# A change to a kernel

A Trainium2 kernel in Tile. Each change is traced through the code before it is run; then its result is given, and at the end why.

## The inputs

From the reference program:

~~~python
D_MODEL = 1024
BATCH = 1
SEQ = 2048
DEPTH = 1
DEC_BATCH = 8
DEC_SEQ = 8
PAST_LEN = 16384
PAGE_SIZE = 128
MIX_DIM = 2 * D_MODEL
CONV_WIDTH = 4
SSD_DIM = D_MODEL
SSD_HEADDIM = 64
SSD_HEADS = SSD_DIM // SSD_HEADDIM
SSD_GROUPS = 4
SSD_HPG = SSD_HEADS // SSD_GROUPS
SSD_STATE = 128
SSD_CONV_DIM = SSD_DIM + 2 * SSD_GROUPS * SSD_STATE
SSD_CHUNK = 128
LRU_DIM = D_MODEL // 2
LRU_BLOCKS = 8
LRU_BLOCK_DIM = LRU_DIM // LRU_BLOCKS
LRU_C = 8.0
S5_DIM = D_MODEL // 2
S5_GROUP = 16
S5_NGROUPS = S5_DIM // S5_GROUP
S5_STATE = 64
EPS = 1e-6
OFF_XBC = SSD_DIM
OFF_DT = OFF_XBC + SSD_CONV_DIM
OFF_LRU = OFF_DT + SSD_HEADS
OFF_LRU_G = OFF_LRU + LRU_DIM
OFF_S5 = OFF_LRU_G + LRU_DIM
OFF_S5_G = OFF_S5 + S5_DIM
IN_DIM = OFF_S5_G + S5_DIM
SPLITS = (OFF_XBC, OFF_DT, OFF_LRU, OFF_LRU_G, OFF_S5, OFF_S5_G)
kernel_name = "hymba_ssd_rglru_s5_step"
_first_inputs = setup_inputs
_narrow_inputs = setup_inputs
~~~

The reference program's inputs, by name, type and shape:

~~~text
x_prompt: float32 [1, 2048, 1024]
x_sample: float32 [8, 8, 1024]
state_ssd: float32 [1, 8, 16, 64, 128]
state_ssd_conv: float32 [1, 8, 3, 2048]
state_lru: float32 [1, 8, 512]
state_lru_conv: float32 [1, 8, 3, 512]
state_s5_re: float32 [1, 8, 32, 64]
state_s5_im: float32 [1, 8, 32, 64]
norm_g: float32 [1, 1024]
w_in: float32 [1, 1024, 5136]
ssd_conv_w: float32 [1, 4, 2048]
ssd_conv_b: float32 [1, 2048]
ssd_dt_bias: float32 [1, 16]
ssd_a_log: float32 [1, 16]
ssd_d: float32 [1, 16]
ssd_norm_g: float32 [1, 1024]
lru_conv_w: float32 [1, 4, 512]
lru_conv_b: float32 [1, 512]
lru_wa: float32 [1, 8, 64, 64]
lru_ba: float32 [1, 512]
lru_wx: float32 [1, 8, 64, 64]
lru_bx: float32 [1, 512]
lru_lambda: float32 [1, 512]
s5_lambda_re: float32 [1, 32, 64]
s5_lambda_im: float32 [1, 32, 64]
s5_log_dt: float32 [1, 32]
s5_b_re: float32 [1, 32, 64, 16]
s5_b_im: float32 [1, 32, 64, 16]
s5_c_re: float32 [1, 32, 16, 64]
s5_c_im: float32 [1, 32, 16, 64]
s5_d: float32 [1, 512]
s5_glu_w: float32 [1, 512, 512]
s5_glu_b: float32 [1, 512]
w_out: float32 [1, 2048, 1024]
final_norm_g: float32 [1024]
~~~

## The kernel

This version passes the check below. Parts that the changes do not touch are left out, as marked.

~~~python
from contextlib import ExitStack, contextmanager
import concourse.bass as bass
import concourse.tile as tile
from concourse import mybir
from concourse._compat import with_exitstack
from concourse.masks import make_identity
F32 = mybir.dt.float32
F16 = mybir.dt.float16
BF16 = mybir.dt.bfloat16
I32 = mybir.dt.int32
AF = mybir.ActivationFunctionType
ALU = mybir.AluOpType
AX = mybir.AxisListType.X
PSUM = bass.MemoryType.PSUM
DRAM = bass.MemoryType.DRAM
SEQ, DB, DS = 2048, 8, 8
NS = DB * DS
T = SEQ + NS
D = 1024
KD = 8
EPS = 1e-6
SG = 512
SEGS = [(0, SG), (SG, SG), (2 * SG, SG), (3 * SG, SG), (SEQ, NS)]
TT_ = [(i * 128, 128) for i in range(16)] + [(SEQ, NS)]
OFF_DT = 3072
NCH = 16
XSC = 2.0 ** 10
XDT = 1
B_LRU, B_LRUG, B_S5, B_S5G = 24, 28, 32, 36
# ... lines 30 to 39 left out
):
    nc = tc.nc
    V, A, G, P, S = nc.vector, nc.scalar, nc.gpsimd, nc.tensor, nc.sync
    const = ctx.enter_context(tc.tile_pool(name="const", bufs=1))
    dram = ctx.enter_context(tc.tile_pool(name="dram", bufs=1, space=DRAM))
    xpool = ctx.enter_context(tc.tile_pool(name="xs", bufs=8))
    wp = ctx.enter_context(tc.tile_pool(name="wp", bufs=6))
    tmp = ctx.enter_context(tc.tile_pool(name="tmp", bufs=2))
    st = ctx.enter_context(tc.tile_pool(name="st", bufs=2))
    pmm = ctx.enter_context(tc.tile_pool(name="pmm", bufs=3, space=PSUM))
# ... lines 50 to 53 left out
    id32 = const.tile([128, 128], F32, name="id32")
# ... lines 55 to 60 left out
    G.affine_select(out=bmask, in_=ones[:NS, :NS].rearrange("p (b t) -> p b t", b=DB), pattern=[[-DS, DB], [0, DS]],
                    compare_op=ALU.is_ge, fill=0.0, base=0, channel_multiplier=1)
    G.affine_select(out=bmask, in_=bmask, pattern=[[DS, DB], [0, DS]],
                    compare_op=ALU.is_ge, fill=0.0, base=DS - 1, channel_multiplier=-1)
    bmf = bmask.rearrange("p b t -> p (b t)")
# ... lines 66 to 68 left out
    A.activation(out=warm, in_=ones[:, 0:1], func=AF.Sqrt)
    cols = const.tile([128, NCOL], F32, name="cols")
    hcols = const.tile([128, NCOL], F32, name="hcols")
    def col(nm, i, src=cols):
        c = COL[nm] + i
        return src[:, c:c + 1]
    def rsqrt_of(out, v, n, scale=1.0, width=1, keep=lambda i: i):
        bufs = 1 if width > 2 else 2
        r0 = tmp.tile([128, width], F32, name="rs0", tag=f"rs0_{width}", bufs=bufs)
        r1 = tmp.tile([128, width], F32, name="rs1", tag=f"rs1_{width}", bufs=bufs)
        keep(A.activation(out=r0[:n], in_=v, func=AF.Sqrt, bias=eps[:n]))
        def rest():
            keep(V.reciprocal(out=r0[:n], in_=r0[:n]))
            keep(V.tensor_tensor(r1[:n], r0[:n], r0[:n], op=ALU.mult))
            keep(V.scalar_tensor_tensor(r1[:n], v, EPS, r1[:n], op0=ALU.add, op1=ALU.mult))
            keep(V.tensor_scalar(r1[:n], r1[:n], -0.5 * scale, 1.5 * scale, op0=ALU.mult, op1=ALU.add))
            keep(V.tensor_tensor(out, r0[:n], r1[:n], op=ALU.mult))
        return rest
    def pow2_bits(out, src, k):
        V.tensor_scalar(out.bitcast(I32), src.bitcast(I32), -1.0, float(k << 23), op0=ALU.mult, op1=ALU.add)
    def exponent(out, src):
        V.tensor_scalar(out, src, 2.0 ** -100, None, op0=ALU.max)
        V.tensor_scalar(out.bitcast(I32), out.bitcast(I32), 0x7F800000, None, op0=ALU.bitwise_and)
    def root_exponent(out, src):
        V.tensor_scalar(out.bitcast(I32), src.bitcast(I32), 0.5, float(4 << 23), op0=ALU.mult, op1=ALU.max)
        V.tensor_scalar(out.bitcast(I32), out.bitcast(I32), 0x7F800000, None, op0=ALU.bitwise_and)
# ... lines 95 to 99 left out
        V.tensor_scalar(k, r, 1.4426950408889634, None, op0=ALU.mult)
        V.tensor_scalar(k, k, 12582912.0, None, op0=ALU.add)
# ... lines 102 to 108 left out
        V.scalar_tensor_tensor(out, p, 1.0, k, op0=ALU.add, op1=ALU.mult)
# ... lines 110 to 115 left out
        V.tensor_scalar(az, u, 2.0, None, op0=ALU.add)
        V.reciprocal(out=az, in_=az)
        V.tensor_tensor(u, u, az, op=ALU.mult)
        V.tensor_tensor(s2, u, u, op=ALU.mult)
# ... lines 120 to 123 left out
        V.scalar_tensor_tensor(u, u, 2.0, az, op0=ALU.mult, op1=ALU.mult)
        V.scalar_tensor_tensor(out, z, 0.0, u, op0=ALU.max, op1=ALU.add)
# ... lines 126 to 132 left out
    def bcast_scales(sq, k0, k1, k2=None, tag="sc", bufs=10, acc=(pss, "s")):
        m = tmp.tile([128, 1], F32, name="sc_m", tag=tag + "_m")
        out = tmp.tile([128, 4], F32, name="sc_out", tag=tag + "_out", bufs=bufs)
        ps = bank(*acc, "ps_sc")[:, 0:1]
        P.matmul(ps, lhsT=ones, rhs=sq, start=True, stop=True)
# ... lines 138 to 144 left out
        V.tensor_tensor(m, m, m, op=ALU.mult)
        return m
    class Block:
        def __init__(self, c0):
            self.done = None
            self.age = 0
            self.left = False
            self.mx = tmp.tile([128, 1], F32, name="w_mx", tag="w_mx", bufs=4)
            self.r = wp.tile([128, KD, 128], F32, name="w32", tag="w32", bufs=2)
            S.dma_start(out=self.r, in_=w_blk[c0])
            self.w = wp.tile([128, 2, KD, 128], F16, name="whl", tag="whl")
            if len(WB) < NMAX:
                V.tensor_reduce(self.mx, self.r.rearrange("p k c -> p (k c)"), axis=AX, op=ALU.max, apply_absolute_value=True)
                squared(self.mx)
            else:
                A.activation(out=self.w[:, 1].bitcast(BF16), in_=self.r, func=AF.Square, accum_out=self.mx)
            if len(WB) < 6:
                self.finish((pss, "s"))
        def finish(self, acc=(pmm, "mm")):
            if self.done is None:
                w = self.w
                su = bcast_scales(self.mx, 204, 244, 243, acc=acc)
                A.activation(out=w[:, 0], in_=self.r, func=AF.Copy, scale=su[:, 0:1])
                V.scalar_tensor_tensor(w[:, 1], self.r, su[:, 0:1], w[:, 0], op0=ALU.mult, op1=ALU.subtract)
                self.done = w, su[:, 1:2], su[:, 2:3]
            return self.done
# ... lines 171 to 185 left out
        for c0 in W_ORDER[len(WB):len(WB) + n]:
# ... lines 187 to 197 left out
        ps = bank(pmm, "mm", "ps_mm")
# ... lines 199 to 203 left out
    def seg_tile(tag, name, s, pool, w=SG, bufs=None, wsmp=NS):
        if s == 4:
            return pool.tile([128, wsmp], F32, name=name + "s", tag=tag + "s", bufs=2 if pool is st else 1)
        return pool.tile([128, w], F32, name=name, tag=tag, bufs=bufs)
    xsm = const.tile([128, 2, KD, NS], F16, name="xsm")
    XH[4], XL[4] = xsm[:, 0], xsm[:, 1]
    XT = {}
    def x_load(s, xp, os=None):
        s0, sn = SEGS[s]
# ... lines 213 to 223 left out
    def x_first(xp):
# ... lines 225 to 228 left out
        def sq(i):
            ss = tmp.tile([128, 1], F32, name="ss2", tag="ss2", bufs=4)
            rs = tmp.tile([128, 1], F32, name="rs2", tag="rs2", bufs=4)
            hl = xp.tile([128, 2, D], F16, name="xhl", tag="xhl", bufs=4)
# ... lines 233 to 238 left out
        def rstd(i):
# ... lines 240 to 243 left out
        def low(i):
            xt, hl, rs = tl[i][:3]
# ... lines 246 to 278 left out
    def x_split(s, xp):
        s0, sn = SEGS[s]
# ... lines 281 to 284 left out
        for o2 in range(0, sn, 256):
            os = [o for o in (o2, o2 + 128) if o < sn]
            m = len(os)
            ss = tmp.tile([128, 2], F32, name="ss2", tag="ss2", bufs=4)
            rs = tmp.tile([128, 2], F32, name="rs2", tag="rs2", bufs=4)
            hls = [xp.tile([128, 2, D], F16, name="xhl", tag="xhl", bufs=4) for _ in os]
            for i, o in enumerate(os):
                xt = XT[s0 + o]
                sq = st.tile([128, D], BF16, name="xsq", tag="yhl", bufs=3)
# ... lines 294 to 296 left out
            for i, o in enumerate(os):
                xt, hl, r = XT[s0 + o], hls[i], rs[:n, i:i + 1]
# ... lines 299 to 309 left out
    class Tail:
        def __init__(self, b):
            self.halo = None
            self.t27 = tails[:, b, :].rearrange("p (a b) -> p a b", b=3)
# ... lines 314 to 325 left out
        A.activation(out=raw[:, 3:SG + 3], in_=ps, func=AF.Copy, scale=un)
# ... lines 327 to 329 left out
    def conv(out, raw, s, w, b):
# ... lines 331 to 334 left out
        else:
            o = out
            tap = [raw[:, j:j + SG] for j in range(4)]
        A.activation(out=o, in_=tap[0], func=AF.Identity, scale=w[0], bias=b)
        for j in range(1, 4):
            V.scalar_tensor_tensor(o, tap[j], w[j], o, op0=ALU.mult, op1=ALU.add)
    def gate(ps, un2, s):
        n = SEGS[s][1]
        th = seg_tile("th", "th", s, st)
        pz = seg_tile("pz", "pz", s, st)
# ... lines 345 to 388 stand in the diff
    SSD_ORD = [(0,), (1,), (2, 4), (3,)]
    dt_all = const.tile([128, 17, 16], F32, name="dt_all")
    nacum = const.tile([128, 17, 16], F32, name="nacum")
    te = const.tile([128, 17, 16], F32, name="te")
    dec = const.tile([128, 16, 16], F32, name="dec")
    decs = const.tile([128, 8, 16], F32, name="decs")
    hd = const.tile([128, 3, 16], F32, name="hd")
# ... lines 396 to 401 stand in the diff
        dtb, nega, dd16 = (hd[:, i, :] for i in range(3))
        exp_acc(nega, nega, [128, 16], tmp, "ex16")
        V.tensor_scalar(nega, nega, -1.0, None, op0=ALU.mult)
        d2 = dd16.rearrange("p (j e) -> p j e", e=2)
        V.tensor_copy(dpair[0:64], d2[0:64, :, 0])
        V.tensor_copy(dpair[64:128], d2[64:128, :, 1])
        w = dp.tile([128, KD, 16], F32, name="wdt")
        S.dma_start(out=w, in_=w_dt)
        mx = tmp.tile([128, 4], F32, name="w_mx", tag="w_mx4")
# ... lines 411 to 413 left out
        A.activation(out=w16[:, :, 0:16], in_=w, func=AF.Copy, scale=su[:, 0:1])
# ... lines 415 to 417 left out
        un = dp.tile([128, 1], F32, name="dtun")
        V.tensor_copy(un, su[:, 1:2])
        DT.update(dtb=dtb, nega=nega, w16=w16, d32=d32, un=un)
    def dt_seg(s):
        w16, d32 = DT["w16"], DT["d32"]
        s0, sn = SEGS[s]
# ... lines 424 to 435 left out
    def dt_finish(dp):
        dtb, nega, d32, un = (DT[x] for x in ("dtb", "nega", "d32", "un"))
        z = dp.tile([128, 17, 16], F32, name="dtz")
        V.tensor_tensor(z, d32[:, :, 0:16], d32[:, :, 16:32], op=ALU.add)
        V.scalar_tensor_tensor(z, z, un, dtb.unsqueeze(1).to_broadcast([128, 17, 16]), op0=ALU.mult, op1=ALU.add)
        softplus(dt_all, z, [128, 17, 16], dp, "spd")
        V.tensor_tensor(z, dt_all, nega.unsqueeze(1).to_broadcast([128, 17, 16]), op=ALU.mult)
        return z
    def dt_sums(dp, dta):
        tri = dp.tile([128, 128], F32, name="tri")
# ... lines 446 to 452 stand in the diff
        flat = dta[:, 0:16, :].rearrange("p c h -> p (c h)")
        ps = bank(pss, "g", "ps_dt")
        P.matmul(ps[:, 0:256], lhsT=tri, rhs=flat, start=True, stop=True)
        P.matmul(ps[:, 256:512], lhsT=stri, rhs=flat, start=True, stop=True)
        V.tensor_scalar(nacum[:, 0:16, :].rearrange("p c h -> p (c h)"), ps[:, 0:256], -1.0, None, op0=ALU.mult)
        A.activation(out=te[:, 0:16, :].rearrange("p c h -> p (c h)"), in_=ps[:, 256:512], func=AF.Exp)
        ps = bank(pss, "y", "ps_dt")
        P.matmul(ps[:, 0:256], lhsT=ones, rhs=flat, start=True, stop=True)
        A.activation(out=dec.rearrange("p c h -> p (c h)"), in_=ps[:, 0:256], func=AF.Exp)
        dtm = dp.tile([NS, 8, 16], F32, name="dtm", tag="spdu", bufs=1)
        V.tensor_tensor(dtm, dta[:NS, 16, :].unsqueeze(1).to_broadcast([NS, 8, 16]),
                        bmask[:, :, 0].unsqueeze(2).to_broadcast([NS, 8, 16]), op=ALU.mult)
        ps = bank(pss, "s", "ps_dt")
        P.matmul(ps[:NS, 0:16], lhsT=tri_s, rhs=dta[:NS, 16, :], start=True, stop=True)
        P.matmul(ps[:NS, 16:32], lhsT=stri_s, rhs=dta[:NS, 16, :], start=True, stop=True)
        V.tensor_scalar(nacum[:NS, 16, :], ps[:NS, 0:16], -1.0, None, op0=ALU.mult)
        A.activation(out=te[:NS, 16, :], in_=ps[:NS, 16:32], func=AF.Exp)
        ps = bank(pss, "g", "ps_dt")
        P.matmul(ps[:, 0:128], lhsT=ones[:NS, :], rhs=dtm.rearrange("p b h -> p (b h)"), start=True, stop=True)
        A.activation(out=decs.rearrange("p b h -> p (b h)"), in_=ps[:, 0:128], func=AF.Exp)
    def dt_rows(sc):
        at = sc.tile([128, 2, 128], F32, name="at", tag="yg5", bufs=2)
        ps = bank(ptp, "tp", "ps_tp")
        for a in range(2):
            P.transpose(ps[:, a * 128:(a + 1) * 128], nacum[:, 8 * a:8 * a + 8, :].rearrange("p c h -> p (c h)"), id32)
# ... lines 478 to 506 stand in the diff
        tp = bank(ptp, "tp", "ps_tp")
        for j in range(2):
            P.transpose(tp[:n, j * 128:(j + 1) * 128], xs[j][:, q0:q0 + n], id32)
        P.transpose(tp[:n, 256:384], BT[:, q0:q0 + n], id32)
        xdt = sp.tile([128, 4, 64], F32, name="xdt", tag="xdt")
        xw = sp.tile([128, 4, 64], F32, name="xw", tag="xw")
        bs = sp.tile([128, 128], F32, name="bs", tag="bs")
        V.tensor_tensor(xdt[:n], tp[:n, 0:256].rearrange("p (h e) -> p h e", h=4),
                        dt_all[:n, c, 4 * g:4 * g + 4].unsqueeze(2).to_broadcast([n, 4, 64]), op=ALU.mult)
        A.copy(bs[:n], tp[:n, 256:384])
        G.tensor_tensor(xw[:n], xdt[:n], te[:n, c, 4 * g:4 * g + 4].unsqueeze(2).to_broadcast([n, 4, 64]), op=ALU.mult)
        return xdt, xw, bs
    def ssd_chunk(sp, g, xs, BT, CT, c, H):
        q0 = (c * 128) % SG
        bcq = sp.tile([128, 4, 128], F32, name="bcq", tag="bcq")
        S.dma_start(out=bcq, in_=aT[c, 4 * g:4 * g + 4, :].unsqueeze(0).to_broadcast([128, 4, 128]))
        xdt, xw, bs = transposed(sp, xs, BT, q0, 128, g, c)
# ... lines 524 to 530 stand in the diff
                P.matmul(o[h], lhsT=xdt[:, h, :], rhs=m[:, h, :], start=True, stop=(c == 0))
            if c:
                for h in (2 * j, 2 * j + 1):
                    P.matmul(o[h], lhsT=H[:, h, :], rhs=ce[:, h, :], start=False, stop=True)
        ps = bank(pss, "s", "ps_s")
        P.matmul(ps[:, 0:256], lhsT=bs, rhs=xw.rearrange("p h e -> p (h e)"), start=True, stop=True)
        hn = sp.tile([128, 4, 64], F32, name="hst", tag="hst")
# ... lines 538 to 547 left out
    def ssd_sample(sp, g, xs, BT, CT):
        n = NS
        bcq = sp.tile([128, 4, 128], F32, name="bcq", tag="bcq")
        S.dma_start(out=bcq[:, :, :n], in_=aTs[4 * g:4 * g + 4, :].unsqueeze(0).to_broadcast([128, 4, n]))
        hbs = []
        for q in range(2):
            hb = sp.tile([128, 4, 4, 64], F32, name="hb", tag="hb", bufs=2)
            S.dma_start(out=hb, in_=ssd_st[g, :, 4 * q:4 * q + 4])
# ... lines 556 to 562 stand in the diff
                h = 2 * j + e
                P.matmul(yp[64 * e:64 * e + 64, 0:n], lhsT=xdt[:n, h, :], rhs=m[:n, h, :n], start=True, stop=False)
            for b in range(8):
                for e in range(2):
                    h = 2 * j + e
                    P.matmul(yp[64 * e:64 * e + 64, 8 * b:8 * b + 8], lhsT=hbs[b // 4][:, b % 4, h, :],
                             rhs=ce[:, h, 8 * b:8 * b + 8], start=False, stop=(b == 7))
            V.scalar_tensor_tensor(xs[j], xs[j], dpair[:, 2 * g + j:2 * g + j + 1], yp[:, 0:n], op0=ALU.mult, op1=ALU.add)
        for q in range(2):
            hb = hbs[q]
            bm = sp.tile([NS, 4, 128], F32, name="bm", tag="bm", bufs=1)
            G.tensor_tensor(bm, bs[:n].unsqueeze(1).to_broadcast([n, 4, 128]),
                            bmask[:, 4 * q:4 * q + 4, 0].unsqueeze(2).to_broadcast([n, 4, 128]), op=ALU.mult)
            G.tensor_tensor(hb, hb, decs[:, 4 * q:4 * q + 4, 4 * g:4 * g + 4].unsqueeze(3).to_broadcast([128, 4, 4, 64]), op=ALU.mult)
            for i in range(2):
                ps = bank(pss, "s", "ps_s")
                for b in range(2):
                    P.matmul(ps[:, 256 * b:256 * b + 256], lhsT=bm[:, 2 * i + b, :], rhs=xw[:n].rearrange("p h e -> p (h e)"),
                             start=True, stop=True)
# ... lines 582 to 596 stand in the diff
            w, un, _ = ws[i]
            b = blks[i]
            raw = conv_raw(in_proj(w, s), un, s, tls[i], stS[:, b, :])
            if s == 3:
                w_ahead()
            x = seg_tile("xxbc"[i] + str(i % 2), "x", s, sx if i < 2 else sp, SG, 5 if i < 2 else 2)
            conv(x, raw, s, [col("sconv_w", 16 * j + b, hcols) for j in range(4)], col("sconv_b", b, hcols))
            th = seg_tile("th", "th", s, st)
            A.activation(out=th, in_=x, func=AF.Tanh)
            V.scalar_tensor_tensor(x, th, 1.0, x, op0=ALU.add, op1=ALU.mult)
            return x
        def gated(j, s, y):
# ... lines 609 to 624 stand in the diff
            for i in range(4):
                for s in segs:
                    xb[s].append(channels(i, s))
            for s in segs:
                x0, x1, BT, CT = xb[s]
                if s == 4:
                    ssd_sample(sp, g, (x0, x1), BT, CT)
                else:
                    for c in range(4 * s, 4 * s + 4):
                        H = ssd_chunk(sp, g, (x0, x1), BT, CT, c, H)
            if 3 in segs:
                S.dma_start(out=o_ssd_p[g], in_=H)
                done()
# ... lines 638 to 646 stand in the diff
        nl = lp.tile([128, 4], F32, name="nl")
        c = COL["lru_lam"]
        V.tensor_scalar(nl, cols[:, c:c + 4], -1.0, None, op0=ALU.mult)
        softplus(cf, nl, [128, 4], lp, "spl")
# ... lines 651 to 659 left out
    def emit_lru(lp, blocks):
        for b in blocks:
            bd = BD[b]
            wx, wg = WB[B_LRU + b], WB[B_LRUG + b]
            row = Row(8 + b, wg)
# ... lines 665 to 669 left out
            for grp in LRU_ORD:
                L = []
                for s in grp:
# ... lines 673 to 698 left out
                    sq = A.activation(out=vw(a2), in_=av, func=AF.Square)
# ... lines 700 to 706 left out
                for s, t, ti, xr, a, vw in L:
# ... lines 708 to 719 left out
                    else:
                        G.tensor_tensor(ti, ti, t, op=ALU.mult)
                        hs = ti
                        V.tensor_tensor_scan(hs, a, ti, hs_prev[:, SG - 1:SG] if s else 0.0, op0=ALU.mult, op1=ALU.add)
                        hv = hs
                        if s == 3:
                            G.tensor_copy(t9[:, b, 0:1], hs[:, SG - 1:SG])
                    pz = gate(in_proj(wg[0], s), wg[2], s)
                    if s == 3:
# ... lines 729 to 743 stand in the diff
        nch = n // 8
        u = xp.tile([128, 8, 64], F32, name="u5", tag="u5", bufs=2)
        A.activation(out=u[:, :, :nch].rearrange("p j c -> p c j"), in_=in_proj(w[0], s).rearrange("p (c j) -> p c j", j=8),
                     func=AF.Copy, scale=w[1])
        S.dma_start(out=ub[b, :, :, s0 // 8:s0 // 8 + nch], in_=u[:, :, :nch])
    def renorm(w):
        t = tmp.tile([128, 2, 16], F32, name="rn_t", tag="rn_t")
        V.tensor_tensor(t, w, w, op=ALU.mult)
# ... lines 752 to 755 left out
    def s5_consts(sc):
        def s16(name, k=1):
            return sc.tile([128, k, 16] if k > 1 else [128, 16], F32, name=name)
        def scr(name, shape):
            return sc.tile(list(shape), F32, name=name, tag="scr", bufs=2)
# ... lines 761 to 772 left out
        dl, mag, th, kk, t1, t2 = (s16(f"s5_{i}") for i in range(6))
        exp_acc(dl, L[:, 2], [128, 16], tmp, "ex16")
        V.tensor_tensor(mag, lre, dl, op=ALU.mult)
        exp_acc(mag, mag, [128, 16], tmp, "ex16")
        V.tensor_tensor(th, lim, dl, op=ALU.mult)
        V.tensor_scalar(kk, th, 0.15915494309189535, None, op0=ALU.mult)
        V.tensor_scalar(kk, kk, 12582912.0, None, op0=ALU.add)
# ... lines 780 to 787 left out
        A.activation(out=uw[:, 0], in_=t1, func=AF.Sin)
        A.activation(out=uw[:, 1], in_=th, func=AF.Sin)
# ... lines 790 to 808 left out
        V.tensor_tensor(dn, lre, lre, op=ALU.mult)
        V.tensor_tensor(t2, lim, lim, op=ALU.mult)
        V.tensor_tensor(dn, dn, t2, op=ALU.add)
        V.reciprocal(out=dn, in_=dn)
        V.tensor_tensor(t4[0], t1, lre, op=ALU.mult)
        V.tensor_tensor(t4[1], ai, lim, op=ALU.mult)
        V.tensor_tensor(t4[2], ai, lre, op=ALU.mult)
        V.tensor_tensor(t4[3], t1, lim, op=ALU.mult)
# ... lines 817 to 838 left out
    TRS = []
    def s5_tables(sc, b):
# ... lines 841 to 873 left out
        if b < 2:
            TRS.append(sc.tile([128, 8, 8, 16], F32, name="TR5", tag=f"TR5{b}"))
# ... lines 876 to 883 left out
        ps = bank(ptp, "tp", "ps_tp")
# ... lines 885 to 892 left out
        S.dma_start(out=dm.rearrange("h g o -> h (g o)"),
                    in_=s5_d[128 * b:128 * b + 128].unsqueeze(0).to_broadcast([16, 128]))
        G.affine_select(out=dm, in_=dm, pattern=[[0, 8], [1, 16]], compare_op=ALU.is_equal, fill=0.0, base=0, channel_multiplier=-1)
# ... lines 896 to 921 left out
    def s5_load(sc):
        if UQ:
            b, j = UQ.pop(0)
            u2 = sc.tile([128, 2, 264], F32, name="u25", tag="u25", bufs=4)
# ... lines 926 to 929 left out
    def s5_core(sc, b, tabs, gates):
        W, CA, sl, TR = tabs
        h0, vl, sS, mag = (K5[x] for x in ("h0", "vl", "sS", "mag"))
        for j in range(4):
            pj = 4 * b + j
            u2 = U5.pop(0)
# ... lines 936 to 970 left out
                yg = sc.tile([128, 264], F32, name="yg5", tag="yg5", bufs=2)
# ... lines 972 to 981 left out
    def s5_last(sc):
# ... lines 983 to 986 left out
        a8 = [Ap[:, q, :, 8:9].to_broadcast([128, 16, 8]) for q in range(2)]
        cmul(V, fin[:, 0, :, 1:9], fin[:, 1, :, 1:9], h0[:, 0], h0[:, 1], a8[0], a8[1], [tF[:, i] for i in range(4)])
        V.tensor_tensor(fin[:, :, :, 1:9], fin[:, :, :, 1:9], sS, op=ALU.add)
        S.dma_start(out=o_s5, in_=fin)
    ZGATES = [(c0, s) for s in ORD for c0 in ZG[:2]] + [(c0, s) for c0 in ZG[2:] for s in ORD]
    def zgates(n):
        for _ in range(n):
            c0, s = ZGATES.pop(0)
# ... lines 995 to 1010 stand in the diff
        mx = tmp.tile([128, 4], F32, name="w_mx", tag="g_mx")
        V.tensor_reduce(mx[:, 0:1], ysq, axis=AX, op=ALU.max)
        su = bcast_scales(mx[:, 0:1], 204, 254, None, "gl", 3, (ptp, "tp"))
        ys = []
        for b in range(4):
            y = gp.tile([128, 2, 8, 264], F16, name="y5", tag="y5", bufs=4)
# ... lines 1017 to 1019 left out
                r = gp.tile([128, 512], F32, name="y32", tag="y5s", bufs=2)[:, :n]
# ... lines 1021 to 1025 left out
    def glu_gw(gp, mb, yun):
        mx = tmp.tile([128, 4], F32, name="w_mx", tag="g_mx")
        r = st.tile([128, 4, 128], F32, name="gw32", tag="raw", bufs=3)
        S.dma_start(out=r, in_=glu_w[mb])
        w = gp.tile([128, 2, 4, 128], F16, name="gw5", tag="gw5", bufs=1)
        A.activation(out=w[:, 1].bitcast(BF16), in_=r, func=AF.Square, accum_out=mx[:, 0:1])
        su = bcast_scales(mx[:, 0:1], 204, 253, None, "gl", 3, (ptp, "tp"))
        un = tmp.tile([128, 1], F32, name="gw_un", tag="gw_un", bufs=4)
        V.tensor_tensor(un, su[:, 1:2], yun, op=ALU.mult)
        A.activation(out=w[:, 0], in_=r, func=AF.Copy, scale=su[:, 0:1])
        V.scalar_tensor_tensor(w[:, 1], r, su[:, 0:1], w[:, 0], op0=ALU.mult, op1=ALU.subtract)
        return w, un
    def emit_glu(gp, lp, ys, mbs):
# ... lines 1039 to 1045 stand in the diff
                y = gp.tile([128, 8, 64], F32, name="y5s", tag="y5s", bufs=2)[:, :, :nch]
                S.dma_start(out=y, in_=yb[mb, :, :, c0:c0 + nch])
                ps = bank(ptp, "tp", "ps_mm")
                for k in range(4):
                    h, l = (ys[k][:, q, :, c0:c0 + nch] for q in range(2))
# ... lines 1051 to 1053 left out
                th = seg_tile("th", "th", s, st)
                A.activation(out=th, in_=ps[:, :n], func=AF.Tanh, scale=un, bias=col("glu_b", mb, hcols))
                g = seg_tile("lg", "g5", s, lp, bufs=5)
                S.dma_start(out=g, in_=pzb[mb, :, s0:s0 + n])
                V.scalar_tensor_tensor(th.rearrange("p (i c) -> p i c", i=8), th.rearrange("p (i c) -> p i c", i=8), 1.0,
# ... lines 1059 to 1066 stand in the diff
        for k in range(k0, k0 + nk):
            if (k - k0) % 2 == 0:
                wo = xpool.tile([128, 2, 2, D], F16, name="wo", tag="xs")
            tiles.append(wo[:, (k - k0) % 2])
            w = wp.tile([128, D], F32, name="wo32", tag="w32", bufs=2)
            S.dma_start(out=w, in_=w_out[k * 128:(k + 1) * 128, :])
            m = tmp.tile([128, 1], F32, name="o_m", tag="o_m")
            r = tmp.tile([128, 1], F32, name="o_r", tag="o_r", bufs=4)
            ng = col("ssd_norm_g", k) if k < 8 else 1.0
            A.activation(out=tiles[-1][:, 1, :].bitcast(BF16), in_=w, func=AF.Square, scale=ng, accum_out=m)
            root_exponent(m, m)
            pow2_bits(r, m, 204)
            pow2_bits(rb[:, k - k0:k - k0 + 1], r, 254)
            if k < 8:
                V.tensor_scalar(r, r, ng, None, op0=ALU.mult)
            A.activation(out=tiles[-1][:, 0, :], in_=w, func=AF.Copy, scale=r)
            V.scalar_tensor_tensor(tiles[-1][:, 1, :], w, r, tiles[-1][:, 0, :], op0=ALU.mult, op1=ALU.subtract)
        return tiles, rb
    def w_out_scale(tiles, rb, k0):
        nk = len(tiles)
        V.tensor_tensor(rb[:, :nk], rb[:, :nk], rinv[:, k0:k0 + nk], op=ALU.mult)
        m1 = tmp.tile([128, 4], F32, name="w_mx", tag="w_mx4")
        V.tensor_reduce(m1[:, 0:1], rb[:, :nk], axis=AX, op=ALU.max)
        su = bcast_scales(squared(m1[:, 0:1]), 190, 254)
        V.tensor_scalar(rb[:, :nk], rb[:, :nk], su[:, 0:1], None, op0=ALU.mult)
        for k, w in enumerate(tiles):
            V.tensor_scalar(w, w, rb[:, k:k + 1], None, op0=ALU.mult)
        return su[:, 1:2]
    def out_half(tiles, yt, n, o, ps, c):
        nk = len(tiles)
        for k, w in enumerate(tiles):
            h, l = yt[k][0][:, o:o + n], yt[k][1][:, o:o + n]
# ... lines 1099 to 1111 stand in the diff
            ps = bank(pmm, "mm", "ps_o")[:n]
            out_half(tiles, yt, n, o, ps, c)
            V.scalar_tensor_tensor(res[:n, c], ps, un, res[:n, c], op0=ALU.mult, op1=ALU.add)
    def out_sample(tiles, yt, un, res):
        ps = bank(pmm, "mm", "ps_o")
        nk = len(tiles)
        for k, w in enumerate(tiles):
            h, l = (yt[k][q][:, :NS] for q in range(2))
            for i, (y, q) in enumerate(((h, 0), (h, 1), (l, 0))):
                for hf in range(2):
                    P.matmul(ps[64 * hf:64 * hf + NS], lhsT=y, rhs=w[:, q, 512 * hf:512 * hf + 512],
                             start=(k == 0 and i == 0), stop=(k == nk - 1 and i == 2))
        V.scalar_tensor_tensor(res, ps, un, res, op0=ALU.mult, op1=ALU.add)
    def out_res(t0, n):
        res = wp.tile([128, D], F32, name="res", tag="whl")
        S.dma_start(out=res[:n], in_=x[t0:t0 + n])
        return res
# ... lines 1129 to 1132 left out
    def pool(stack, name, side, bufs=1):
        return stack.enter_context(tc.tile_pool(name=name, bufs=bufs, side=side, reuse_waits="tile"))
# ... lines 1135 to 1137 left out
    dp = pool(p0, "dtp", "right")
    x_load(0, xp, [0])
    gbc = xp.tile([128, D], F32, name="gbc", tag="gbc", bufs=1)
    S.dma_start(out=gbc, in_=norm_g.unsqueeze(0).to_broadcast([128, D]))
    x_load(0, xp, [128, 256, 384])
    S.dma_start(out=cols, in_=chan)
    first = x_first(xp)
    V.tensor_scalar(hcols, cols, 0.5, None, op0=ALU.mult)
# ... lines 1146 to 1179 left out
    sc = pool(s5, "s5c", "right")
# ... lines 1181 to 1194 left out
    gp = pool(ga, "glu", "left")
# ... lines 1196 to 1203 left out
    sA, sB = ExitStack(), ExitStack()
    sx = pool(sA, "ssx", "left")
    sp = pool(sB, "ssw", "right", 2)
    for g in range(4):
# ... lines 1208 to 1215 stand in the diff
    for i, (t0, n) in enumerate(TT_):
        s = min(t0 // SG, 4)
        o = t0 - SEGS[s][0]
        P.matmul(ps[:n, i:i + 1], lhsT=sqacc[s][:, o:o + n], rhs=ones[:, 0:1], start=True, stop=True)
    P.matmul(ps[NS:, 16:17], lhsT=sqacc[4], rhs=ones[:, 0:1], start=True, stop=True)
    V.tensor_scalar(ss17, ps[:, 0:17], 1.0 / D, None, op0=ALU.mult)
    rsqrt_of(rstd, ss17, 128, 1.0, 17)()
    S.dma_start(out=o_conv, in_=tails)
    S.dma_start(out=o_lru, in_=t9)
    sA.close()
    ob = pool(oq, "outb", "left")
# ... lines 1227 to 1248 stand in the diff
    pair = ob.tile([128, 2, NS], F32, name="pair")
# ... lines 1250 to 1288 stand in the diff
    A.activation(out=yo, in_=res, func=AF.Square, scale=D ** -0.5, accum_out=ss)
    ps = bank(pss, "g", "ps_q")[:, 0:1]
    P.matmul(ps, lhsT=pair.rearrange("p f t -> p (f t)"), rhs=ss, start=True, stop=True)
    rsqrt_of(rs, ps, 128)()
    V.scalar_tensor_tensor(yo, res, rs, fgs, op0=ALU.mult, op1=ALU.mult)
    for hf in range(2):
        S.dma_start(out=o_y[SEQ:SEQ + NS, 512 * hf:512 * hf + 512], in_=yo[64 * hf:64 * hf + 64])
    oq.close()
def lay_out(i):
# ... lines 1298 to 1305 left out
    bs = [i[n][0].reshape(16, 128, 16).transpose(1, 0, 2).reshape(128, 256) for n in ("s5_b_re", "s5_b_im")]
    cs = [i[n][0].reshape(16, 2, 16, 64).transpose(1, 3, 0, 2).reshape(128, 256) for n in ("s5_c_re", "s5_c_im")]
    hs = [i[n][0].reshape(8, 16, 128).transpose(2, 1, 0).reshape(128, 128) for n in ("state_s5_re", "state_s5_im")]
    rows = lambda a: a.reshape(24, -1, 128).transpose(2, 1, 0).reshape(128, -1)
    st = cat([rows(i["state_ssd_conv"][0]), rows(i["state_lru_conv"][0]),
# ... lines 1311 to 1342 left out
def kernel(**inputs):
# ... lines 1344 to 1350 left out
    for name, a in lay_out({k: _np.asarray(v) for k, v in inputs.items()}).items():
        arrays[f"in_{name}_dram"] = a
        args.append(nc.dram_tensor(f"in_{name}_dram", a.shape, _mybir.dt.from_np(a.dtype), kind="ExternalInput").ap())
    for i, shape in enumerate(OUTS):
        args.append(nc.dram_tensor(f"out_{i}_dram", shape, _mybir.dt.float32, kind="ExternalOutput").ap())
# ... lines 1356 to 1359 left out
~~~

## The check

Each version is built for the chip and then run in the instruction-level simulator with its race detector on. The run must end, and the outputs must be finite and agree with the reference within bounds. A version can fail by a data race, a semaphore race, a deadlock, NaN or inf, wrong values, a read of memory that it has not written, or a refusal by the build. The simulator fills memory that was never written with NaN and refuses most reads of bytes that still belong to an earlier tile. Tile gives a tile its slot at its first write; tiles of one tag take their slots in the order in which the code first writes them, while other ready work may be reordered; a deadlock over slots is found when the kernel is built.

## Change 1, to the kernel above

~~~diff
--- before.py
+++ after.py
@@ -345,44 +345,28 @@
         A.activation(out=th, in_=ps, func=AF.Tanh, scale=un2)
         V.scalar_tensor_tensor(pz, th, 1.0, ps, op0=ALU.add, op1=ALU.mult)
         return pz
-    ysp = dram.tile([16, 128, 2, T], F16, name="ysp")
+    ysp = dram.tile([16, 128, T], F32, name="ysp")
     rinv = const.tile([128, 16], F32, name="rinv")
+    rsc = const.tile([128, 16], F32, name="rsc")
     class Row:
-        def __init__(self, kt, un2, c=1.0):
-            self.kt, self.w, self.c = kt, un2, c
+        def __init__(self, kt, un):
+            self.kt, self.un = kt, un
             self.mx = tmp.tile([128, 5], F32, name="y_mx", tag="y_mx", bufs=6)
-            self.seg = {}
-        @property
-        def un2(self):
-            return self.w[2] if isinstance(self.w, Block) else self.w
-        def add(self, s, g):
-            self.seg[s] = g
-            V.tensor_reduce(self.mx[:, s:s + 1], g, axis=AX, op=ALU.max, apply_absolute_value=True)
-        def squares(self, s, g, out):
-            self.seg[s] = g
-            A.activation(out=out, in_=g, func=AF.Square, accum_out=self.mx[:, s:s + 1])
-        def finish(self, sums=False, keep=None):
+        def add(self, s, g, out):
+            un = self.un[2] if isinstance(self.un, Block) else self.un
+            n = SEGS[s][1]
+            S.dma_start(out=ysp[self.kt, :, SEGS[s][0]:SEGS[s][0] + n], in_=g)
+            A.activation(out=out[:, :n], in_=g, func=AF.Square, scale=un, accum_out=self.mx[:, s:s + 1])
+            if s == 3:
+                self.finish(un)
+        def finish(self, un):
             m = tmp.tile([128, 1], F32, name="y_m", tag="y_m")
-            r = tmp.tile([128, 1], F32, name="y_r", tag="y_r", bufs=3)
-            V.tensor_reduce(m, self.mx, axis=AX, op=ALU.add if sums else ALU.max)
-            ri = rinv[:, self.kt:self.kt + 1]
-            if sums:
-                root_exponent(m, m)
-                pow2_bits(r, m, 204)
-                pow2_bits(ri, r, 254)
-            else:
-                exponent(m, m)
-                pow2_bits(r, m, 268)
-                pow2_bits(ri, r, 254)
-                V.tensor_scalar(ri, ri, self.un2, self.c, op0=ALU.mult, op1=ALU.mult)
-            for s in range(5):
-                s0, n = SEGS[s]
-                g = self.seg[s]
-                hl = keep[:, :, s0:s0 + n] if keep else st.tile([128, 2, SG], F16, name="yhl", tag="yhl", bufs=3)[:, :, :n]
-                A.activation(out=hl[:, 0], in_=g, func=AF.Copy, scale=r)
-                V.scalar_tensor_tensor(hl[:, 1], g, r, hl[:, 0], op0=ALU.mult, op1=ALU.subtract)
-                if not keep:
-                    S.dma_start(out=ysp[self.kt, :, :, s0:s0 + n], in_=hl)
+            r, ri = rsc[:, self.kt:self.kt + 1], rinv[:, self.kt:self.kt + 1]
+            V.tensor_reduce(m, self.mx, axis=AX, op=ALU.add)
+            root_exponent(m, m)
+            pow2_bits(r, m, 204)
+            pow2_bits(ri, r, 254)
+            V.tensor_scalar(r, r, un, None, op0=ALU.mult)
     ORD = [0, 4, 1, 2, 3]
     LRU_ORD = [(0, 4, 1), (2, 3)]
     MIX = [([0], []), ([1], [0, 1]), ([2], [2, 3])]
@@ -396,6 +380,9 @@
     dpair = const.tile([128, 8], F32, name="dpair")
     aT = dram.tile([NCH, 16, 128], F32, name="aT")
     aTs = dram.tile([16, NS], F32, name="aTs")
+    eT = dram.tile([NCH, 16, 128], F32, name="eT")
+    eTs = dram.tile([16, NS], F32, name="eTs")
+    tri_s = const.tile([NS, NS], F32, name="tri_s")
     DT = {}
     def dt_w(dp):
         S.dma_start(out=hd, in_=heads.unsqueeze(0).to_broadcast([128, 3, 16]))
@@ -446,7 +433,6 @@
         G.affine_select(out=tri, in_=ones, pattern=[[1, 128]], compare_op=ALU.is_ge, fill=0.0, base=0, channel_multiplier=-1)
         stri = dp.tile([128, 128], F32, name="stri")
         G.affine_select(out=stri, in_=ones, pattern=[[-1, 128]], compare_op=ALU.is_gt, fill=0.0, base=0, channel_multiplier=1)
-        tri_s = dp.tile([NS, NS], F32, name="tri_s")
         G.tensor_tensor(tri_s, tri[:NS, :NS], bmf, op=ALU.mult)
         stri_s = dp.tile([NS, NS], F32, name="stri_s")
         G.tensor_tensor(stri_s, stri[:NS, :NS], bmf, op=ALU.mult)
@@ -478,29 +464,33 @@
         P.transpose(ps[:16, 256:320], nacum[:NS, 16, :], id32[:NS, :NS])
         V.tensor_scalar(at.rearrange("p a q -> p (a q)"), ps[:, 0:256], -1.0, None, op0=ALU.mult)
         S.dma_start(out=aT.rearrange("(a c) h q -> (c h) a q", a=2), in_=at)
+        et = sc.tile([128, 2, 128], F32, name="et", tag="yg5", bufs=2)
+        A.activation(out=et.rearrange("p a q -> p (a q)"), in_=ps[:, 0:256], func=AF.Exp, scale=-1.0)
+        S.dma_start(out=eT.rearrange("(a c) h q -> (c h) a q", a=2), in_=et)
         ats = sc.tile([16, NS], F32, name="ats", tag="yg5", bufs=2)
         V.tensor_scalar(ats, ps[:16, 256:320], -1.0, None, op0=ALU.mult)
         S.dma_start(out=aTs, in_=ats)
+        ets = sc.tile([16, NS], F32, name="ets", tag="yg5", bufs=2)
+        A.activation(out=ets, in_=ps[:16, 256:320], func=AF.Exp, scale=-1.0)
+        S.dma_start(out=eTs, in_=ets)
     sqacc = {}
     def scores(sp, g, BT, CT, q0, n, bcq, c):
         gp = bank(pss, "g", "ps_g")
         P.matmul(gp[:n, :n], lhsT=BT[:, q0:q0 + n], rhs=CT[:, q0:q0 + n], start=True, stop=True)
         e = sp.tile([128, 4, 128], F32, name="e", tag="e")
-        G.tensor_tensor(e[:n, :, :n], bcq[:n, :, :n], nacum[:n, c, 4 * g:4 * g + 4].unsqueeze(2).to_broadcast([n, 4, n]),
-                        op=ALU.add)
-        G.affine_select(out=e[:n, :, :n], in_=e[:n, :, :n], pattern=[[0, 4], [1, n]], compare_op=ALU.is_ge, fill=-200.0,
-                        base=0, channel_multiplier=-1)
-        A.activation(out=e[:n, :, :n], in_=e[:n, :, :n], func=AF.Exp)
-        gb = gp[:n, :n]
+        gm = sp.tile([128, 128], F32, name="gm", tag="gm")[:n, :n]
+        for h in range(4):
+            A.activation(out=e[:n, h, :n], in_=bcq[:n, h, :n], func=AF.Exp, bias=nacum[:n, c, 4 * g + h:4 * g + h + 1])
         if c == 16:
-            gm = sp.tile([128, 128], F32, name="gm", tag="bs")
-            gb = gm[:n, :n]
-            V.tensor_tensor(gb, gp[:n, :n], bmf, op=ALU.mult)
-        V.tensor_tensor(e[:n, :, :n], e[:n, :, :n], gb.unsqueeze(1).to_broadcast([n, 4, n]), op=ALU.mult)
+            V.tensor_tensor(gm, gp[:n, :n], tri_s, op=ALU.mult)
+        else:
+            A.copy(gm, gp[:n, :n])
+            G.affine_select(out=gm, in_=gm, pattern=[[1, n]], compare_op=ALU.is_ge, fill=0.0, base=0, channel_multiplier=-1)
+        V.scalar_tensor_tensor(e[:n, :, :n], e[:n, :, :n], 1.0, gm.unsqueeze(1).to_broadcast([n, 4, n]), op0=ALU.min, op1=ALU.mult)
         return e
-    def c_decayed(sp, CT, q0, n, bcq):
+    def c_decayed(sp, CT, q0, n, src):
         ce = sp.tile([128, 4, 128], F32, name="ce", tag="ce")
-        A.activation(out=ce[:, :, :n], in_=bcq[:, :, :n], func=AF.Exp)
+        S.dma_start(out=ce[:, :, :n], in_=src.unsqueeze(0).to_broadcast([128, 4, n]))
         G.tensor_tensor(ce[:, :, :n], ce[:, :, :n], CT[:, q0:q0 + n].unsqueeze(1).to_broadcast([128, 4, n]), op=ALU.mult)
         return ce
     def transposed(sp, xs, BT, q0, n, g, c):
@@ -524,7 +514,7 @@
         m = scores(sp, g, BT, CT, q0, 128, bcq, c)
         yp = bank(pss, "y", "ps_y")
         if c:
-            ce = c_decayed(sp, CT, q0, 128, bcq)
+            ce = c_decayed(sp, CT, q0, 128, eT[c, 4 * g:4 * g + 4, :])
         o = [yp[64 * (h % 2):64 * (h % 2) + 64, (h // 2) * 128:(h // 2) * 128 + 128] for h in range(4)]
         for j in range(2):
             for h in (2 * j, 2 * j + 1):
@@ -556,7 +546,7 @@
             hbs.append(hb)
         xdt, xw, bs = transposed(sp, xs, BT, 0, n, g, 16)
         m = scores(sp, g, BT, CT, 0, n, bcq, 16)
-        ce = c_decayed(sp, CT, 0, n, bcq)
+        ce = c_decayed(sp, CT, 0, n, eTs[4 * g:4 * g + 4, :])
         for j in range(2):
             yp = bank(pss, "y", "ps_y")
             for e in range(2):
@@ -582,15 +572,10 @@
                 hv = hb[:, 2 * i:2 * i + 2].rearrange("p b h e -> p (b h e)")
                 V.tensor_tensor(hv, hv, ps, op=ALU.add)
             S.dma_start(out=o_ssd_s[g, :, 4 * q:4 * q + 4], in_=hb)
-    SSD_ROWS = []
-    def ssd_rows(keep=(None, None)):
-        for k in keep:
-            if SSD_ROWS:
-                SSD_ROWS.pop(0).finish(True, k)
     def ssd_group(sx, sp, g, done):
         blks = [2 * g, 2 * g + 1, 8 + g, 12 + g]
         ws = [WB[c0] for c0 in SB(g)]
-        rows = [Row(2 * g + j, None) for j in range(2)]
+        rows = [Row(2 * g + j, unz[:, 2 * g + j:2 * g + j + 1]) for j in range(2)]
         tls = [Tail(b) for b in blks]
         H = None
         def channels(i, s):
@@ -609,16 +594,13 @@
             s0, n = SEGS[s]
             pz = seg_tile("pz", "pz", s, st)
             S.dma_start(out=pz, in_=zb[2 * g + j, :, s0:s0 + n])
-            th = seg_tile("th", "th", s, st)
-            A.activation(out=th, in_=pz, func=AF.Tanh)
-            V.scalar_tensor_tensor(pz, th, 1.0, pz, op0=ALU.add, op1=ALU.mult)
             V.tensor_tensor(y, y, pz, op=ALU.mult)
             if g == 0 and j == 0:
                 sqacc[s] = sx.tile([128, SEGS[s][1]], F32, name="sqacc", tag=f"sqacc{s}", bufs=1)
-                rows[j].squares(s, y, sqacc[s])
+                rows[j].add(s, y, sqacc[s])
             else:
                 sq = seg_tile("th", "sq", s, st)
-                rows[j].squares(s, y, sq)
+                rows[j].add(s, y, sq)
                 G.tensor_tensor(sqacc[s], sqacc[s], sq, op=ALU.add)
         for segs in SSD_ORD:
             xb = {s: [] for s in segs}
@@ -638,9 +620,6 @@
             for j in range(2):
                 for s in segs:
                     gated(j, s, xb[s][j])
-            if 0 in segs:
-                ssd_rows()
-        SSD_ROWS.extend(rows)
     t9 = const.tile([128, 4, 9], F32, name="t9")
     cf = const.tile([128, 4], F32, name="cf")
     def lru_const(lp):
@@ -729,15 +708,15 @@
                         w_ahead()
                     g = seg_tile("lg", "lg", s, lp, bufs=5)
                     V.tensor_tensor(vw(g), vw(pz), hv, op=ALU.mult)
-                    row.add(s, g)
+                    row.add(s, g, pz)
                     if s == 4:
                         hs = hs_prev
-            row.finish()
     ub = dram.tile([4, 128, 8, 264], F32, name="ub")
     yb = dram.tile([4, 128, 8, 264], F32, name="yb")
     pzb = dram.tile([4, 128, T], F32, name="pzb")
     zb = dram.tile([8, 128, T], F32, name="zb")
     un5 = const.tile([128, 4], F32, name="un5")
+    unz = const.tile([128, 8], F32, name="unz")
     ysq = const.tile([128, 32], F32, name="ysq")
     def s5_u(w, b, s, xp):
         s0, n = SEGS[s]
@@ -995,16 +974,11 @@
             w, _, un2 = WB[c0]
             s0, n = SEGS[s]
             ps = in_proj(w, s)
-            if c0 < 8:
-                pz = seg_tile("pz", "pz", s, st)
-                A.activation(out=pz, in_=ps, func=AF.Copy, scale=un2)
-                S.dma_start(out=zb[c0, :, s0:s0 + n], in_=pz)
-            else:
-                b = c0 - B_S5G
-                if s == 0:
-                    V.tensor_copy(un5[:, b:b + 1], un2)
-                pz = gate(ps, un2, s)
-                S.dma_start(out=pzb[b, :, s0:s0 + n], in_=pz)
+            un, dst = (unz[:, c0:c0 + 1], zb[c0]) if c0 < 8 else (un5[:, c0 - B_S5G:c0 - B_S5G + 1], pzb[c0 - B_S5G])
+            if s == 0:
+                V.tensor_scalar(un, un2, 1.0 if c0 < 8 else 0.5, None, op0=ALU.mult)
+            pz = gate(ps, un2, s)
+            S.dma_start(out=dst[:, s0:s0 + n], in_=pz)
             if s == 3:
                 w_ahead()
     def glu_load(gp):
@@ -1039,7 +1013,7 @@
         ys, yun = ys
         for mb in mbs:
             gw, un = glu_gw(gp, mb, yun)
-            row = Row(12 + mb, un5[:, mb:mb + 1], 0.5)
+            row = Row(12 + mb, un5[:, mb:mb + 1])
             for s in range(5):
                 s0, n = SEGS[s]
                 c0, nch = s0 // 8, n // 8
@@ -1059,8 +1033,7 @@
                                        y, op0=ALU.add, op1=ALU.mult)
                 V.tensor_tensor(g.rearrange("p (c i) -> p c i", i=8), g.rearrange("p (c i) -> p c i", i=8),
                                 th.rearrange("p (i c) -> p c i", i=8), op=ALU.mult)
-                row.add(s, g)
-            row.finish()
+                row.add(s, g, th)
     def w_out_rows(k0, nk):
         tiles = []
         rb = tmp.tile([128, 8], F32, name="rb", tag="rb", bufs=3)
@@ -1099,13 +1072,15 @@
             P.matmul(ps, lhsT=h, rhs=w[:, 0, c], start=(k == 0), stop=False)
             P.matmul(ps, lhsT=h, rhs=w[:, 1, c], start=False, stop=False)
             P.matmul(ps, lhsT=l, rhs=w[:, 0, c], start=False, stop=(k == nk - 1))
-    def load_yt(k0, k1, t0, n, pool, tag, bufs=None):
-        out = []
-        for q in range(2):
-            t = pool.tile([128, k1 - k0, SG if tag == "yt1" else 256], F16, name="yt", tag=tag, bufs=bufs)
-            S.dma_start(out=t[:, :, :n], in_=ysp[k0:k1, :, q, t0:t0 + n].rearrange("k p t -> p k t"))
-            out.append(t)
-        return [(out[0][:, k, :], out[1][:, k, :]) for k in range(k1 - k0)]
+    def load_yt(k0, t0, n):
+        r = oa.tile([128, 8, 256], F32, name="y32", tag="y32", bufs=2)
+        S.dma_start(out=r[:, :, :n], in_=ysp[k0:k0 + 8, :, t0:t0 + n].rearrange("k p t -> p k t"))
+        hl = (oa if k0 else ob).tile([128, 8, 2, 256], F16, name="yt", tag=f"yt{k0}", bufs=2)
+        for k in range(8):
+            c = rsc[:, k0 + k:k0 + k + 1]
+            A.activation(out=hl[:, k, 0, :n], in_=r[:, k, :n], func=AF.Copy, scale=c)
+            V.scalar_tensor_tensor(hl[:, k, 1, :n], r[:, k, :n], c, hl[:, k, 0, :n], op0=ALU.mult, op1=ALU.subtract)
+        return [(hl[:, k, 0, :], hl[:, k, 1, :]) for k in range(8)]
     def out_part(tiles, yt, un, n, o, res):
         for hf in range(2):
             c = slice(512 * hf, 512 * hf + 512)
@@ -1208,8 +1183,6 @@
         ssd_group(sx, sp, g, sB.close if g == 3 else (lambda: None))
     oq = ExitStack()
     oa = pool(oq, "outa", "right")
-    ylast = [oa.tile([128, 2, T], F16, name="ylast", tag=f"ylast{j}") for j in range(2)]
-    ssd_rows(ylast)
     rstd = const.tile([128, 17], F32, name="rstd")
     ss17 = const.tile([128, 17], F32, name="ss17")
     ps = bank(pss, "g", "ps_g")
@@ -1227,22 +1200,16 @@
     NPRE = 6
     w1, rb1 = w_out_rows(8, 8)
     u1 = w_out_scale(w1, rb1, 8)
-    w0, rb0 = w_out_rows(0, 6)
+    w0, rb0 = w_out_rows(0, 8)
+    pre = []
+    for i in range(NPRE):
+        if i % 2 == 0:
+            yt1 = load_yt(8, 128 * i, 256)
+        pre.append(out_res(128 * i, 128))
+        out_part(w1, yt1, u1, 128, 128 * (i % 2), pre[i])
     u0 = w_out_scale(w0, rb0, 0)
-    w2, rb2 = w_out_rows(6, 2)
-    pre = []
-    yt0 = load_yt(0, 6, 0, 256, oa, "yt0", 4)
-    for i in range(NPRE):
-        if i == 4:
-            yt1 = load_yt(8, 16, SG, SG, ob, "yt1", 4)
-        elif i % 2 == 0:
-            yt1 = load_yt(8, 16, 128 * i, 256, wp, "whl")
-        pre.append(out_res(128 * i, 128))
-        out_part(w1, yt1, u1, 128, 128 * (i % 2) if i < 4 else 128 * (i - 4), pre[i])
-    u2 = w_out_scale(w2, rb2, 6)
-    rsu = tmp.tile([128, 2, 17], F32, name="rsu", tag="rsu", bufs=1)
-    V.tensor_scalar(rsu[:, 0], rstd, u0, None, op0=ALU.mult)
-    V.tensor_scalar(rsu[:, 1], rstd, u2, None, op0=ALU.mult)
+    rsu = tmp.tile([128, 17], F32, name="rsu", tag="rsu", bufs=1)
+    V.tensor_scalar(rsu, rstd, u0, None, op0=ALU.mult)
     fg = ob.tile([128, D], F32, name="fg")
     S.dma_start(out=fg, in_=final_g.unsqueeze(0).to_broadcast([128, D]))
     fgs = ob.tile([128, 512], F32, name="fgs")
@@ -1250,39 +1217,33 @@
     for hf in range(2):
         S.dma_start(out=fgs[64 * hf:64 * hf + 64], in_=final_g[512 * hf:512 * hf + 512].unsqueeze(0).to_broadcast([64, 512]))
         G.tensor_tensor(pair[:, hf], id32[:, 0:NS], id32[:, NS:], op=ALU.add)
-    for s in range(4):
-        s0, sn = SEGS[s]
-        if s > 1:
-            yt1 = load_yt(8, 16, s0, sn, ob, "yt1", 4)
-        for t0 in range(s0, s0 + sn, 128):
-            n = 128
-            i, o = t0 // 128, t0 - s0
-            if i % 2 == 0 and i:
-                yt0 = load_yt(0, 6, t0, 256, oa, "yt0", 4)
-            yt2 = [(y[:, 0, t0:], y[:, 1, t0:]) for y in ylast]
-            if i < NPRE:
-                res = pre[i]
-            else:
-                res = out_res(t0, n)
-                out_part(w1, yt1, u1[:n], n, o, res)
-            out_part(w0, yt0, rsu[:n, 0, i:i + 1], n, o % 256, res)
-            out_part(w2, yt2, rsu[:n, 1, i:i + 1], n, 0, res)
-            ss = tmp.tile([128, 1], F32, name="ss", tag="ss", bufs=4)
-            rs = tmp.tile([128, 1], F32, name="rs", tag="rs", bufs=4)
-            yo = wp.tile([128, D], F32, name="yo", tag="w32", bufs=2)
-            A.activation(out=yo[:n], in_=res[:n], func=AF.Square, scale=D ** -0.5, accum_out=ss[:n])
-            rsqrt_of(rs[:n], ss[:n], n)()
-            V.scalar_tensor_tensor(yo[:n], res[:n], rs[:n], fg[:n], op0=ALU.mult, op1=ALU.mult)
-            S.dma_start(out=o_y[t0:t0 + n], in_=yo[:n])
-    yt1 = load_yt(8, 16, SEQ, NS, ob, "yt1", 4)
-    yt0 = load_yt(0, 6, SEQ, NS, oa, "yt0", 4)
-    yt2 = [(y[:, 0, SEQ:], y[:, 1, SEQ:]) for y in ylast]
+    n = 128
+    for i in range(16):
+        t0, o = 128 * i, 128 * (i % 2)
+        if i % 2 == 0:
+            yt0 = load_yt(0, t0, 256)
+            if i >= NPRE:
+                yt1 = load_yt(8, t0, 256)
+        if i < NPRE:
+            res = pre[i]
+        else:
+            res = out_res(t0, n)
+            out_part(w1, yt1, u1, n, o, res)
+        out_part(w0, yt0, rsu[:, i:i + 1], n, o, res)
+        ss = tmp.tile([128, 1], F32, name="ss", tag="ss", bufs=4)
+        rs = tmp.tile([128, 1], F32, name="rs", tag="rs", bufs=4)
+        yo = wp.tile([128, D], F32, name="yo", tag="w32", bufs=2)
+        A.activation(out=yo[:n], in_=res[:n], func=AF.Square, scale=D ** -0.5, accum_out=ss[:n])
+        rsqrt_of(rs[:n], ss[:n], n)()
+        V.scalar_tensor_tensor(yo[:n], res[:n], rs[:n], fg[:n], op0=ALU.mult, op1=ALU.mult)
+        S.dma_start(out=o_y[t0:t0 + n], in_=yo[:n])
+    yt1 = load_yt(8, SEQ, NS)
+    yt0 = load_yt(0, SEQ, NS)
     res = wp.tile([128, 512], F32, name="ress", tag="whl")
     for hf in range(2):
         S.dma_start(out=res[64 * hf:64 * hf + 64], in_=x[SEQ:SEQ + NS, 512 * hf:512 * hf + 512])
     out_sample(w1, yt1, u1, res)
-    out_sample(w0, yt0, rsu[:, 0, 16:17], res)
-    out_sample(w2, yt2, rsu[:, 1, 16:17], res)
+    out_sample(w0, yt0, rsu[:, 16:17], res)
     ss = tmp.tile([128, 1], F32, name="ss", tag="ss", bufs=4)
     rs = tmp.tile([128, 1], F32, name="rs", tag="rs", bufs=4)
     yo = wp.tile([128, 512], F32, name="yos", tag="w32", bufs=2)
~~~

### Trace

1. Hunks in order.
- `Row`: `ysp` becomes F32 [16,128,T]; new `rsc`; `add` stores `g` by DMA, squares it with `scale=un` into `mx[:, s]`, and calls `finish` at `s == 3`.
- New DRAM `eT`, `eTs`; `tri_s` moves to `const`.
- `dt_rows`: new tiles `et`, `ets` (tag `yg5`, bufs 2), Exp from bank `tp`.
- `scores`: four Exp with a bias, `gm` under the new tag `gm`, `min 1.0` then multiply.
- `c_decayed`: `ce` loaded from `eT`/`eTs`.
- `ssd_rows` removed; rows take `unz`; `gated` drops the Tanh.
- LRU: `row.add(s, g, pz)`, `row.finish()` removed; new `unz`.
- `zgates`: one path through `gate`; `un5` halved.
- GLU: `row.add(s, g, th)`, `row.finish()` removed.
- `load_yt`: tags `y32`, `yt0`, `yt8`; hi/lo split with `rsc`.
- Output: `w_out_rows(0, 8)`, `ylast` and `w2` removed, flat loop of 16.

2. Are all five columns of `mx` written when `finish` reads them? `finish` runs `V.tensor_reduce(m, self.mx, axis=AX, op=ALU.add)` over [128,5], called from `add` under `if s == 3`.
- SSD: `SSD_ORD = [(0,), (1,), (2, 4), (3,)]` gives 0, 1, 2, 4, 3. Segment 3 is last and the tile is complete.
- LRU: `LRU_ORD = [(0, 4, 1), (2, 3)]` gives 0, 4, 1, 2, 3, also complete.
- GLU: the context line reads `for s in range(5):` and ends in `row.add(s, g, th)`. For the first `mb`: s=0 writes column 0, s=1 column 1, s=2 column 2, s=3 column 3 and then `self.finish(un)` at once. Column 4 is written on the trip s=4, later in program order.
- The `accum_out=self.mx[:, s:s + 1]` of `add` is the only writer of `mx` in the class, and `__init__` only allocates. The diff leaves the loop header unchanged.
- Tile records the reduce as a read that precedes the s=4 write, so the s=4 activation waits for the reduce. The stale read happens on every schedule.

3. What does column 4 hold? Tag `y_mx` has `bufs=6`. Rows: 4 LRU, 4 GLU, 8 SSD, 16 in all. The driver lines that order LRU and GLU are left out; pool `glu` opens before the SSD pools, so at most 4 LRU rows precede the first GLU row. That row is at most the fifth tile of the tag. Either its slot is fresh and bytes 16 to 19 of each partition were never written, or it is reused and the bytes belong to an earlier row. Both are reads of memory this tile has not written. If the value went through as NaN fill, `m` would be NaN entering `root_exponent`, and `rsc[:, 12+mb]`, `rinv[:, 12+mb]` would be garbage. The read itself comes first.

4. `dt_rows`: three slots or two? Tag `yg5` holds 2; writes go `at`, `et`, `ats`, `ets`. `ats` needs the slot of `at`, freed by the DMA to `aT`, which depends on neither `ats` nor `ets`. `ets` follows the DMA of `et` likewise. VectorE and ScalarE both read one `tp` bank; Tile serialises two engines on one bank. Values: `nacum` is minus the cumulative sum, so `scale=-1.0` gives exp of a non-positive sum, at most 1. No cycle and no overflow here.

5. `scores`: can the Exp overflow? Before, `affine_select` with `fill=-200.0` masked the tile ahead of the Exp. Now `e[p,h,q] = exp(bcq[q] + nacum[p])` = exp(acum[q] − acum[p]) is taken unmasked. For q < p the argument is positive, the sum of `dt·|A|` over up to 127 steps. FP32 exp overflows above about 88.7, so a mean `dt·|A|` of 0.7 suffices at p=127, q=0. The input draw is left out, so this is possible and not shown. The next line has `op0=ALU.min` with 1.0 ahead of `op1=ALU.mult`: min(inf, 1) = 1, times `gm` = 0 gives 0. The final tile is finite; only the intermediate may hold inf. This code runs in `ssd_group`, whose pools open after pool `glu`.
- `gm`: `A.copy` from PSUM, then `G.affine_select` on SBUF only, keeping q − p ≥ 0. Legal for GpSimd. For c=16, `tri_s` = `tri * bmf` is written in `dt_sums` and now lives in `const`; one PSUM input only.
- The bias `nacum[:n, c, 4g+h]` is a per-partition column; for c=16 rows `:NS` are written by `V.tensor_scalar(nacum[:NS, 16, :], ...)`.

6. `c_decayed`: `eT[c, 4g:4g+4, :]` has the layout of `aT`, written with the same rearrange, and equals the old `exp(bcq)`. It is a DRAM pool tile, so the load is ordered behind the store. For c=16 `eTs[4g:4g+4, :]` is [4,64], matching `ce[:, :, :64]`.

7. Gate scales. Old z path: pz = ps·un2, then (tanh(pz)+1)·pz. New: `gate` gives (tanh(ps·un2)+1)·ps, and `un = un2·1.0` restores the factor inside the Square and in `r`. `sqacc` therefore receives the same squares as before. `unz[:, c0]` is written at s=0, the first of `ORD`, and read in `ssd_group`. For GLU the old `un2·0.5` in `ri` is now `un5`. For LRU `wg[2]` with c=1.0 matches `self.un[2]`; the left-out part of `Block` resolves the index, as `wg[2]` is printed in `gate(...)`. In every row `r·ri` = constant·`un`, where previously `un` sat in `ri`; the product is kept.

8. Square outputs into `pz` and `th`: both were last read by the `V.tensor_tensor` that forms `g`, a write-after-read on one tile that Tile orders. `out[:, :n]` fits: 512 columns, or 64 for s=4.

9. Output slots. `w_out_rows(8, 8)` and `(0, 8)` take 4 + 4 tiles of tag `xs`, `bufs=8`; earlier 4+3+1 = 8. `pre` holds 6 tiles of `whl` with `bufs=6`; formerly `yt1` shared that tag, now it does not. `res` at i=6 needs `pre[0]` released, which happens at i=0. `yt8` bufs 2: loads at i=0, 2, 4, each consumed by `out_part(w1, ...)` with `u1` ready. In the main loop i=6 loads `yt0` and `yt1` at t0=768, offset `o`=0; i=15 uses the load at 1792 with `o`=128. The sample loads fill `:64` and `out_sample` reads `[:, :NS]`. `rb` is [128,8], enough for nk=8.

10. Space. `oa`: `y32` 2×8 KiB + `yt8` 2×8 KiB = 32 KiB, against `ylast` 2×8448 B + `yt0` 4×3072 B = 29184 B. `ob`: 16 KiB against 32 KiB. `sp` gains `gm` 2×512 B, `const` gains under 400 B. The total cannot be formed; growth is small.

11. Ranking. The read of `mx[:, 4]` in GLU's `finish` is certain on every schedule and follows from printed lines. The inf in `e` depends on unseen inputs and sits in SSD code placed after the GLU pool. No build refusal was found. The forecast is a failure on a read of unwritten or stale memory in the `y_mx` tile, with NaN as the next most likely report.

Verdict before the run: it reads memory that it has not written, or goes out of bounds (chance of passing: 3 in 100).

### Result

The version read memory that it had not written, or went out of bounds.

~~~text
RuntimeError: Attempt to read data for sbuf tensor y_mx_6522 (id: 803) accessed memory that's partially uninitialized
~~~

## Why change 1 failed

Another version passed the same check. Against the failing version (the hunks that bear on the fault; 5 others are left out):

~~~diff
--- before.py
+++ after.py
@@ -352,12 +352,14 @@
         def __init__(self, kt, un):
             self.kt, self.un = kt, un
             self.mx = tmp.tile([128, 5], F32, name="y_mx", tag="y_mx", bufs=6)
+            self.left = 5
         def add(self, s, g, out):
             un = self.un[2] if isinstance(self.un, Block) else self.un
             n = SEGS[s][1]
             S.dma_start(out=ysp[self.kt, :, SEGS[s][0]:SEGS[s][0] + n], in_=g)
             A.activation(out=out[:, :n], in_=g, func=AF.Square, scale=un, accum_out=self.mx[:, s:s + 1])
-            if s == 3:
+            self.left -= 1
+            if not self.left:
                 self.finish(un)
         def finish(self, un):
             m = tmp.tile([128, 1], F32, name="y_m", tag="y_m")
~~~

The rule comes from the code: `finish` reduces all five columns of `y_mx` in `V.tensor_reduce(m, self.mx, axis=AX, op=ALU.add)`, so all five `add` calls must precede it. The change triggers it under `if s == 3`. That suits the SSD order 0, 1, 2, 4, 3 and the LRU order 0, 4, 1, 2, 3, where segment 3 comes last. In `emit_glu` the loop is `for s in range(5):`, so the reduce is traced after columns 0 to 3 are written and before `accum_out=self.mx[:, s:s + 1]` writes column 4. The message reports a partially uninitialized `y_mx_6522`. It does not name the row, but only GLU rows have this order. In the kernel before the change, `row.finish()` stood after the loop and protected the read.

The repair sets `self.left = 5`, counts down in `add` and calls `finish` at zero, so the reduce follows the fifth write in any segment order. This is a cure.

A chip would be harmed too, by the code alone: the sum would take whatever bytes column 4 held and omit segment 4's squares, and `rsc` and `rinv` for rows 12 to 15 derive from it. How far the outputs would move is not run.

The trace in hindsight. The forecast was right. Step 2 decided it, by running the three segment orders against `if s == 3` and finding column 4 unwritten in the GLU loop. One clause of step 7 is false: `un` sat in `ri` before the change only for the LRU and GLU rows; the SSD rows finished with `sums` true, so their `ri` had no such factor and `un2` was applied to `pz` in `zgates`. This does not touch the fault. Step 3 rested on left-out driver lines for the row order; the message settles its doubt in part: the read is refused as uninitialized, before any NaN report. Steps 5 and 11 assumed, from left-out lines, that GLU runs before SSD. Step 7 rested on the left-out part of `Block`. The possible inf from the unmasked Exp in step 5 is not reported by the message, and the hunks of the passing version printed here do not show whether that Exp was changed.

To carry over. When a finishing step moves from after a loop into the per-item call and is keyed on one index value, list the iteration order of every caller and check that the keyed index comes last in each. Every column that the finishing reduce reads must have its write earlier in program order.
